# A change to a kernel

A Trainium2 kernel in raw Bass. Each change is traced through the code before it is run; then its result is given, and at the end why.

## The inputs

From the reference program:

~~~python
D_MODEL = 2048
BATCH = 1
SEQ = 512
DEPTH = 1
CHUNK = 64
HEAD_DIM = 128
SWA_Q_HEADS = 8
SWA_KV_HEADS = 2
SWA_GROUP = SWA_Q_HEADS // SWA_KV_HEADS
WINDOW = 128
WINDOW_CHUNKS = WINDOW // CHUNK
FOX_HEADS = 8
Q_BLOCK = 128
ROPE_THETA = 10000.0
D_FF = ((8 * D_MODEL // 3 + 255) // 256) * 256
EPS = 1e-6
NEG_INF = -1e30
SWA_Q_W = SWA_Q_HEADS * HEAD_DIM
SWA_KV_W = SWA_KV_HEADS * HEAD_DIM
FOX_W = FOX_HEADS * HEAD_DIM
IN_WIDTHS = (SWA_Q_W, SWA_KV_W, SWA_KV_W, FOX_W, FOX_W, FOX_W, FOX_HEADS, D_MODEL, D_MODEL)
IN_TOTAL = sum(IN_WIDTHS)
kernel_name = 'hybrid_swa_sink_fox_swiglu_adaln_block'
_drawn_inputs = setup_inputs
def setup_inputs(seed: int = 0) -> dict:
    key = jax.random.key(seed)
    ks = jax.random.split(key, 20)
    L, D = DEPTH, D_MODEL
    def nrm(k, shape, scale):
        return jax.random.normal(k, shape, jnp.float32) * scale
    return {
        'x': nrm(ks[0], (BATCH, SEQ, D), 1.0),
        'c': nrm(ks[1], (BATCH, D), 1.0),
        'w_ada': nrm(ks[2], (L, D, 6 * D), 0.5 * D ** -0.5),
        'b_ada': nrm(ks[3], (L, 6 * D), 0.01),
        'norm1_w': 1.0 + nrm(ks[4], (L, D), 0.02),
        'w_in': nrm(ks[5], (L, D, IN_TOTAL), D ** -0.5),
        'b_forget': 1.0 + nrm(ks[6], (L, FOX_HEADS), 0.5),
        'swa_q_norm_w': 1.0 + nrm(ks[7], (L, HEAD_DIM), 0.02),
        'swa_k_norm_w': 1.0 + nrm(ks[8], (L, HEAD_DIM), 0.02),
        'swa_sinks': nrm(ks[9], (L, SWA_Q_HEADS), 0.5),
        'fox_q_norm_w': 1.0 + nrm(ks[10], (L, HEAD_DIM), 0.02),
        'fox_k_norm_w': 1.0 + nrm(ks[11], (L, HEAD_DIM), 0.02),
        'w_o_swa': nrm(ks[12], (L, SWA_Q_W, D), SWA_Q_W ** -0.5),
        'w_o_fox': nrm(ks[13], (L, FOX_W, D), FOX_W ** -0.5),
        'w_out': nrm(ks[14], (L, D, D), D ** -0.5),
        'norm2_w': 1.0 + nrm(ks[15], (L, D), 0.02),
        'w_ffn_in': nrm(ks[16], (L, D, 2 * D_FF), D ** -0.5),
        'w_ffn_out': nrm(ks[17], (L, D_FF, D), D_FF ** -0.5),
    }
def setup_inputs(seed=0):
    import zlib
    import numpy as np
    out = dict(_drawn_inputs(seed))
    spreads = {}
    factors = {'b_ada': 5.848,
     'norm1_w': 8.0,
     'swa_q_norm_w': 8.0,
     'swa_k_norm_w': 8.0,
     'swa_sinks': 8.0,
     'fox_q_norm_w': 8.0,
     'fox_k_norm_w': 8.0,
     'norm2_w': 8.0}
    for name, (base, spread) in spreads.items():
        noise = np.random.default_rng([zlib.crc32(name.encode()), seed]).standard_normal(out[name].shape)
        drawn = base * np.exp(spread * noise) if base else spread * noise
        out[name] = __import__('jax').numpy.asarray(drawn.astype(out[name].dtype))
    for name, factor in factors.items():
        out[name] = (out[name] * factor).astype(out[name].dtype)
    return out
~~~

## The kernel

This version passes the check below. Parts that the changes do not touch are left out, as marked.

~~~python
from contextlib import ExitStack
import numpy as np
import concourse.bass as bass
from concourse import mybir
P = 128
ALU = mybir.AluOpType
ACT = mybir.ActivationFunctionType
F32 = mybir.dt.float32
F32R = mybir.dt.float32r
D = 2048
S = 512
TB = S // P
KD = D // P
DH = 128
HQ = 8
KVH = 2
GROUP = HQ // KVH
CHUNK = 64
DFF = ((8 * D // 3 + 255) // 256) * 256
EPS = 1e-6
NEG = -1e30
SCALE = DH ** -0.5
# ... lines 23 to 30 left out
IN_TOTAL = G0 + 2 * D
UK = 4
UN = 2 * P
RING = 4
LEAD = 3
GK = 2
G_N = KD // GK
F_R = G_N
A_R, A_N, A_I = F_R + KD // UK, 8, HQ
B_R, B_N, B_I = A_R + A_N * A_I, 8, HQ
C_R, C_N, C_I = B_R + B_N * B_I, 4, D // UN
D_R, D_N, D_I = C_R + C_N * C_I, 8, D // UN // 2
E_R, E_N, E_I = D_R + D_N * D_I, 24, DFF // (UK * P)
STEP = KD // UK
ADA0_STEPS = 2 * D // UN
ADA_A, ADA_C = ADA0_STEPS, ADA0_STEPS + 2 * A_I
ADA_D = ADA_C + C_I
F_U = STEP * ADA0_STEPS
A_U = F_U + KD // UK
B_U = A_U + 2 * A_N * A_I
C_U = B_U + B_N * B_I
D_U = C_U + 2 * C_N * C_I
E_U = D_U + 2 * D_N * D_I
CONST_W = P + 3 * S + 2 * P + HQ
# ... lines 55 to 67 left out
def build_block(nc, x, c, w_ada, b_ada, norm1_w, w_in, b_forget, swa_q_norm_w, swa_k_norm_w,
                swa_sinks, fox_q_norm_w, fox_k_norm_w, w_o_swa, w_o_fox, w_out, norm2_w,
                w_ffn_in, w_ffn_out, consts, out):
    with ExitStack() as ctx:
        def sem(name):
            return ctx.enter_context(nc.semaphore(name))
        T = 4 * S
        arena_base = (nc.sbuf_base + 31) // 32 * 32
        arena_bytes = nc.sbuf_usable_end - arena_base
        def at(name, offset, cols, dt=F32):
            assert offset + 4 * cols <= arena_bytes, (name, offset, cols)
            return nc.alloc_sbuf_tensor_at(name, [P, cols], dt, offset=arena_base + offset)
        H = 0
        STORE = H + 2 * KD * T
        RAW = STORE + 36 * T
        WHI = RAW + RING * 4 * UK * UN
        WLO = WHI + RING * 4 * UK * UN
        SMALL = WLO + RING * 4 * UK * UN
        FORGET = SMALL + 2560
        TAB = FORGET + 2 * T
        WORK = TAB + 2 * T
# ... lines 89 to 92 left out
        w_hi = at("w_hi", WHI, RING * UK * UN, F32R)
        w_lo = at("w_lo", WLO, RING * UK * UN, F32R)
# ... lines 95 to 97 left out
        g_raw = at("g_raw", STORE + 2 * TB * 4 * D, 2 * GK * 4 * P)
# ... lines 99 to 106 left out
        x2 = at("x2", STORE, KD * S)
# ... lines 108 to 127 left out
        ident, ones, mod, bada, vec = (small[n] for n in ("ident", "ones", "mod", "bada", "vec"))
        cact, a1, a2, wy, wx = (small[n] for n in ("cact", "a1", "a2", "wy", "wx"))
        sinks, sel, bf, eps, ss, rr = (small[n] for n in ("sinks", "sel", "bf", "eps", "ss", "rr"))
        colraw, rowmax, negmax, rowsum = (small[n] for n in ("colraw", "rowmax", "negmax", "rowsum"))
        esink, rinv, sinkcol = (small[n] for n in ("esink", "rinv", "sinkcol"))
        fq_rows = at("fq_rows", FORGET, S, F32R)
        fk_rows = at("fk_rows", FORGET + T, S, F32R)
# ... lines 135 to 148 left out
        BW = TAB + T + 8 * P
        logits = at("logits", BW, 10 * P)
        pt = at("pt", BW + 40 * P, 10 * P)
        o_rows = at("o_rows", BW + 40 * P, S)
        gst = at("gst", BW + 80 * P, 2 * S)
        q_fox = at("q_fox", BW + 40 * P, S)
        fq_head = at("fq_head", BW + 40 * P + T, S, F32R)
        q_swa = at("q_swa", BW + 80 * P + T, S)
        gates = at("gates", W4, 4 * S)
        fz = at("fz", STORE + 4 * T, 4 * S)
        bank = [ctx.enter_context(nc.psum_tensor(f"bank{b}", [P, S], F32)) for b in range(8)]
        x_fm = nc.dram_tensor("x_fm", [KD, P, S], F32).ap()
        gate_fm = nc.dram_tensor("gate_fm", [2 * KD, P, S], F32).ap()
        raw_landed = [sem(f"raw_landed{s}") for s in range(RING)]
        hi_done, lo_done, unit_done = sem("hi_done"), sem("lo_done"), sem("unit_done")
        ada_mac, ada_summed, ada_cols = sem("ada_mac"), sem("ada_summed"), sem("ada_cols")
# ... lines 165 to 172 left out
        x_turned, xt_copied, x_spilled, xn_ready = (
            sem("x_turned"), sem("xt_copied"), sem("x_spilled"), sem("xn_ready"))
        h_full, h_hi_done, h_ready = sem("h_full"), sem("h_hi_done"), sem("h_ready")
        act_evicted = sem("act_evicted")
        tab_landed, vec_zeroed, y_rooted, x_rooted = sem("tab_landed"), sem("vec_zeroed"), sem("y_rooted"), sem("x_rooted")
        sink_set, sumsq_zero, a1_step = sem("sink_set"), sem("sumsq_zero"), sem("a1_step")
        f_act, f_dve = sem("f_act"), sem("f_dve")
        y_posts, y_stats, y_chain = sem("y_posts"), sem("y_stats"), sem("y_chain")
        x_posts, x_stats, x_chain = sem("x_posts"), sem("x_stats"), sem("x_chain")
        masks_landed = sem("masks_landed")
        q_copied, fq_done = sem("q_copied"), sem("fq_done")
        s_done, s_stats, negmax_done, p_done, sums_added, rinv_done = (
            sem("s_done"), sem("s_stats"), sem("negmax_done"), sem("p_done"), sem("sums_added"), sem("rinv_done"))
# ... lines 186 to 193 left out
        g_act, u_mul, u_hi_done, u_ready = sem("g_act"), sem("u_mul"), sem("u_hi_done"), sem("u_ready")
        acc_done = sem("acc_done")
# ... lines 196 to 206 left out
        def tile(t, n, width=S):
            if isinstance(n, int):
                return t[:, n * width:(n + 1) * width]
            return t[:, bass.ds(n * width, width)]
        def col(t, n, k=1):
            return t[:, n:n + k] if isinstance(n, int) else t[:, bass.ds(n, k)]
        def unit(t, u):
            return t[:, (u % RING) * UK * UN:(u % RING + 1) * UK * UN]
# ... lines 215 to 220 left out
        after = {id(a): b for a, b in zip((ph_f, ph_a, ph_b, ph_c, ph_d),
                                          (ph_a, ph_b, ph_c, ph_d, ph_e))}
        def ahead(ph, i, j, last):
            j += LEAD
            if j < ph["n"]:
                return ph, i, j
            if not last:
                return ph, i + 1, j - ph["n"]
            if ph is ph_e:
                return None
            return after[id(ph)], 0, j - ph["n"]
        def numbers(ph, i, j):
            k = 2 if ph["ada"] is not None else 1
            u = ph["u"] + k * j
            return ph["r"] + ph["n"] * i + j, u % RING, u // RING + i * (k * ph["n"] // RING)
        def each(eng, n, body):
            if n > 1:
                with eng.Fori(0, n - 1) as i:
                    body(i, False)
            body(n - 1, True)
        fox_blocks = [list(range(qb + 1)) for qb in range(TB)]
        swa_blocks = [list(range(max(qb - 1, 0), qb + 1)) for qb in range(TB)]
        def starts(blocks):
            n, got = 0, []
            for b in blocks:
                got.append(n)
                n += len(b)
            return got
# ... lines 249 to 265 left out
            def load(u, src, width=UN):
                dst = unit(w_raw, u).rearrange("p (k n) -> p k n", k=UK)
                sp.dma_start(dst[:, :, 0:width], src).then_inc(raw_landed[u % RING], 32)
            def load_pair(u, kq, col0, col1):
                dst = unit(w_raw, u).rearrange("p (k n) -> p k n", k=UK)
                for t, c0 in enumerate((col0, col1)):
                    sp.dma_start(dst[:, :, t * P:(t + 1) * P],
                                 w_in_k[:, kq * UK:(kq + 1) * UK, bass.ds(c0, P)]).then_inc(raw_landed[u % RING], 16)
            def load_ada(u, kq, c0):
                load(u, w_ada_k[:, kq * UK:(kq + 1) * UK, bass.ds(c0, UN)])
            def split(r):
                sp.wait_ge(lo_done, r + 1)
            def summed(a):
                sp.wait_ge(ada_mac, UK * (a + 1))
# ... lines 280 to 286 left out
            def load_first(p, slot):
                k0 = p * GK
                rows = w_in_k[:, k0:k0 + GK, KA0:KA0 + 4 * P] if isinstance(p, int) else \
                    w_in_k[:, bass.ds(k0, GK), KA0:KA0 + 4 * P]
                sp.dma_start(g_raw[:, slot * GK * 4 * P:(slot + 1) * GK * 4 * P].rearrange("p (k n) -> p k n", k=GK),
                             rows).then_inc(g_landed[slot], 16)
# ... lines 293 to 363 left out
        def _(pe):
            def gemm(r, slot, hi, lo, k0, banks, first, last, ready=None, reads=None, ks=range(UK)):
                if ks[0] == 0:
                    pe.wait_ge(lo_done, r + 1)
                whi, wlo = unit(w_hi, slot), unit(w_lo, slot)
                for k in ks:
                    if ready is not None:
                        pe.wait_ge(ready, reads(k0 + k))
                    for t, b in enumerate(banks):
                        cols = slice(k * UN + t * P, k * UN + (t + 1) * P)
                        first_k, last_k = first and k == 0, last and k == UK - 1
                        xh, xl = tile(hi, k0 + k), tile(lo, k0 + k)
                        nc.tensor.matmul(bank[b][:], lhsT=whi[:, cols], rhs=xh, start=first_k, stop=False)
                        nc.tensor.matmul(bank[b][:], lhsT=whi[:, cols], rhs=xl, start=False, stop=False)
                        mm = nc.tensor.matmul(bank[b][:], lhsT=wlo[:, cols], rhs=xh, start=False, stop=last_k)
                if ks[-1] == UK - 1:
                    mm.then_inc(unit_done, 1)
            def cols_of_step(s):
                pe.wait_ge(ada_summed, s + 3)
                pe.wait_ge(col_copied, s + 1)
                for t in range(2):
                    mm = nc.tensor.matmul(bank[4][:, t:t + 1], lhsT=ada_sum[:, t * P:(t + 1) * P],
                                          rhs=ones[:, 0:1], start=True, stop=True)
                mm.then_inc(ada_cols, 1)
# ... lines 388 to 425 left out
            def y_post(y, evicted):
                pe.wait_ge(act_evicted, evicted)
                pe.wait_ge(y_stats, y + 1)
                nc.tensor.matmul(bank[6][:], lhsT=ones[:], rhs=tile(sq, 0), start=True, stop=True)
                for tb in range(TB):
                    mm = nc.tensor.transpose(bank[7][:, tb * P:(tb + 1) * P],
                                             sq[:, S + tb * P:S + (tb + 1) * P], ident[:])
                mm.then_inc(y_posts, 1)
# ... lines 434 to 460 left out
            def probabilities(blocks, where, n):
                pe.wait_ge(p_done, n)
                for b in range(sum(len(x) for x in blocks)):
                    bk, cb = where[b]
                    mm = nc.tensor.transpose(bank[bk][:, cb * P:(cb + 1) * P], logits[:, b * P:(b + 1) * P], ident[:])
                mm.then_inc(p_turned, 1)
            def weighted_values(blocks, v0, n):
                pe.wait_ge(pt_act, n)
                pe.wait_ge(pt_dve, n)
                for qb, b0 in enumerate(starts(blocks)):
                    for m, kb in enumerate(blocks[qb]):
                        v = val[:, bass.ds(v0 + kb * P, P)]
                        mm = nc.tensor.matmul(bank[4][:, qb * P:(qb + 1) * P],
                                              lhsT=pt[:, (b0 + m) * P:(b0 + m + 1) * P], rhs=v,
                                              start=m == 0, stop=m == len(blocks[qb]) - 1)
                mm.then_inc(pv_done, 1)
            def turn_output(n):
                pe.wait_ge(o_scaled, n)
                for qb in range(TB):
                    mm = nc.tensor.transpose(bank[5][:, qb * P:(qb + 1) * P], o_rows[:, qb * P:(qb + 1) * P], ident[:])
                mm.then_inc(o_turned, 1)
            pe.wait_ge(y_stats, KVH + HQ + 1)
            pe.wait_ge(col_copied, ADA_C + 1)
            with pe.Fori(0, B_I) as h:
                for j in range(B_N):
# ... lines 486 to 521 left out
                    if j == 7:
                        pe.wait_ge(o_ready, 2 * h + 3)
                        turn_output(2 * h + 2)
            pe.wait_ge(act_evicted, 34)
            with pe.Fori(0, C_I) as i:
                pe.wait_ge(o_ready, 2 * HQ + 2)
                for j in range(C_N):
                    if j == 0:
                        pe.wait_ge(m_step, 6 * i + 2)
                    if j == 2:
                        pe.wait_ge(act_evicted, 35)
                        pe.wait_ge(m_step, 6 * i + 4)
                    hi, lo = ((oa_hi, oa_lo), (of_hi, of_lo))[j // 2]
# ... lines 535 to 545 left out
                         m_ready if j < 4 else None, lambda k: k + 3)
                    if j in (2, 6):
                        cols_of_step(ADA_D + 2 * i + j // 4)
            pe.wait_ge(x2_summed, KD + 2)
            pe.wait_ge(col_copied, ADA_D + 2 * D_I + 1)
            nc.tensor.matmul(bank[4][:], lhsT=ones[:], rhs=sumsq[:], start=True, stop=True).then_inc(r2_sum, 1)
            with pe.Fori(0, E_I) as i:
                waits = [(acc_done, 7, 8), (acc_done, 8, 8), (act_evicted, 36, 2), (u_mul, 2, 4),
                         (act_evicted, 37, 2), (u_mul, 4, 4)] + [(acc_done, 9 + n, 8) for n in range(6)]
                def banks_free(q):
                    s0, n0, step0 = waits[q]
                    pe.wait_ge(s0, i * step0 + n0)
                    return ((2, 3), (0, 1))[q % 2]
                for q in range(4):
                    banks = banks_free(q)
                    for j in range(4 * q, 4 * q + 4):
                        gemm(E_R + E_N * i + j, E_R + j, h_hi, h_lo, UK * (j % 4), banks, j % 4 == 0,
                             j % 4 == 3, h_ready if q == 0 else None, lambda k: KD + k + 3)
                for ks in ((0, 1), (2, 3)):
                    for q in (4, 5):
                        j = 12 + q
                        banks = banks_free(q) if ks[0] == 0 else ((2, 3), (0, 1))[q % 2]
                        gemm(E_R + E_N * i + j, E_R + j, u_hi, u_lo, 0, banks, True, True, u_ready,
                             lambda k: i * UK + k + 1, ks)
                for q in range(6, 12):
                    j = 12 + q
                    gemm(E_R + E_N * i + j, E_R + j, u_hi, u_lo, 0, banks_free(q), True, True)
            for m in range(TB * TB):
                n4, tb = m // TB, m % TB
                if tb == 0:
                    pe.wait_ge(acc_done, 8 * E_I + (2 * n4 + 2 if n4 == 0 else 8))
                if m >= 8:
                    pe.wait_ge((out_copied_a, out_copied_d)[m % 2], (m - 8) // 2 + 1)
                for q in range(TB):
                    f0 = (n4 * TB + q) * S + tb * P
                    mm = nc.tensor.transpose(bank[(m + 4) % 8][:, q * P:(q + 1) * P], x2[:, f0:f0 + P], ident[:])
                mm.then_inc(o_block_turned, 1)
        @block.scalar
        def _(act):
            def split(ph, i, j, last):
                at_ = ahead(ph, i, j, last)
                if at_ is None:
                    return
                r, slot, use = numbers(*at_)
                act.wait_ge(raw_landed[slot], use * 32 + 32)
                if not isinstance(r, int) or r >= RING:
                    act.wait_ge(unit_done, r - RING + 1)
                ws = numbers(at_[0], 0, at_[2])[0] % RING
                n = P if at_[0] is ph_f else UN
                view = [unit(t, s).rearrange("p (k n) -> p k n", k=UK)[:, :, 0:n]
                        for t, s in ((w_raw, slot), (w_hi, ws))]
                nc.scalar.activation(view[1], view[0], ACT.Copy).then_inc(hi_done, 1)
            def copy_cols(s):
                act.wait_ge(ada_cols, s + 2)
                act.wait_ge(mod_ready, s + 1)
                nc.scalar.activation(colraw[:], bank[4][:, 0:2], ACT.Copy).then_inc(col_copied, 1)
# ... lines 602 to 621 left out
            def h_tile(n, k, t, src, a, b, whole):
                act.wait_ge(h_ready, n + 1)
                nc.scalar.activation(tile(whole, t), src, ACT.Identity, scale=a, bias=b).then_inc(h_full, 1)
                act.wait_ge(h_full, n + 1)
                nc.scalar.activation(tile(h_hi, k), tile(whole, t), ACT.Copy).then_inc(h_hi_done, 1)
            with act.Fori(0, G_N // 4) as i:
                for q in range(4):
                    p = 4 * i + q
                    act.wait_ge(g_landed[q % 2], 32 * i + 16 * (q // 2) + 16)
                    nc.scalar.activation(unit(w_hi, q), g_raw[:, (q % 2) * UK * UN:(q % 2 + 1) * UK * UN],
                                         ACT.Copy).then_inc(hi_done, 1)
                    copy_cols(2 * p)
                    copy_cols(2 * p + 1)
# ... lines 635 to 639 left out
            def y_evict(y, b):
                nc.scalar.activation(tile(sq, 0), bank[b][:], ACT.Square)
                nc.scalar.activation(tile(rot, y), bank[b][:], ACT.Copy)
                nc.scalar.activation(tile(sq, 1), bank[b + 1][:], ACT.Copy).then_inc(act_evicted, 1)
            def y_roots(y):
                act.wait_ge(y_posts, y + 1)
                nc.scalar.activation(tile(rs, 0), bank[6][:], ACT.Sqrt, bias=eps[:], scale=1.0 / DH).then_inc(y_rooted, 1)
                nc.scalar.activation(tile(val, y), bank[7][:], ACT.Copy).then_inc(y_stats, 1)
            for j in range(LEAD):
                split(ph_f, 0, j - LEAD, False)
            act.wait_ge(unit_done, G_N)
            y_evict(0, 2)
            for j in range(4):
                split(ph_f, 0, j, True)
                if j == 1:
                    y_roots(0)
                    y_evict(1, 0)
            act.wait_ge(unit_done, F_R + 4)
            act.wait_ge(tab_landed, 16 * 5)
            nc.scalar.activation(fz[0:HQ, 0:S], bank[5][0:HQ, :], ACT.Identity, bias=bf[0:HQ, :]).then_inc(act_evicted, 1)
            def forget():
                act.wait_ge(f_dve, 1)
                nc.scalar.activation(fz[0:HQ, 2 * S:3 * S], fz[0:HQ, S:2 * S], ACT.Exp).then_inc(f_act, 1)
                act.wait_ge(f_act, 1)
                nc.scalar.activation(fz[0:HQ, 3 * S:4 * S], fz[0:HQ, 2 * S:3 * S], ACT.Ln,
                                     bias=ones[0:HQ, 0:1]).then_inc(f_act, 1)
            forget()
            def heads(i, last):
                for j in range(A_N):
                    split(ph_a, i, j, last)
                    if j == 1:
                        act.wait_ge(x_chain, 4 * i + 4)
                        act.wait_ge(y_chain, 6 * i + 6)
                        y_roots(i + 1)
                    if j == 3:
                        copy_cols(ADA_A + 2 * i)
                    if j == 4:
                        act.wait_ge(unit_done, A_R + A_N * i + 4)
                        nc.scalar.activation(tile(sq, 0), bank[2][:], ACT.Square)
                        nc.scalar.activation(tile(sq, 1), bank[3][:], ACT.Square)
                        nc.scalar.activation(tile(qf, i), bank[2][:], ACT.Copy)
                        nc.scalar.activation(tile(kf, i), bank[3][:], ACT.Copy).then_inc(act_evicted, 1)
                    if j == 5:
                        act.wait_ge(x_posts, i + 1)
                        act.wait_ge(y_chain, 6 * i + 12)
                        for t in range(2):
                            nc.scalar.activation(tile(rs, t), bank[4 + t][:], ACT.Sqrt, bias=eps[:],
                                                 scale=1.0 / DH).then_inc(x_stats if t else x_rooted, 1)
                    if j == 7:
                        copy_cols(ADA_A + 2 * i + 1)
                act.wait_ge(unit_done, A_R + A_N * i + 8)
                y_evict(i + KVH, 0)
            each(act, A_I, heads)
            act.wait_ge(x_chain, 4 * A_I + 4)
            act.wait_ge(y_chain, 6 * (KVH + HQ - 1))
            y_roots(KVH + HQ - 1)
            def exponentials(blocks, n, h=None):
                act.wait_ge(negmax_done, n)
                for qb, b0 in enumerate(starts(blocks)):
                    w = slice(b0 * P, (b0 + len(blocks[qb])) * P)
                    ex = nc.scalar.activation(logits[:, w], logits[:, w], ACT.Exp, bias=negmax[:, qb:qb + 1],
                                              accum_out=rowsum[:, qb:qb + 1])
                if h is not None:
                    ex = nc.scalar.activation(esink[:], negmax[:], ACT.Exp, bias=sinkcol[:])
                ex.then_inc(p_done, 1)
            def gate(b, n):
                for t in range(2):
                    g = nc.scalar.activation(tile(gst, t), bank[b + t][:], ACT.Sigmoid)
                g.then_inc(act_evicted, 1)
            def head_pair(h, last):
                for j in range(B_N):
# ... lines 711 to 733 left out
            def merge(i, last):
                for j in range(C_N):
                    split(ph_c, i, j, last)
                    if j == 2:
                        copy_cols(ADA_C + i)
                act.wait_ge(m_step, 6 * i + 12)
                for t in range(2):
                    nc.scalar.activation(tile(h_hi, 2 * i + t), tile(gates, t), ACT.Copy).then_inc(m_hi_done, 1)
            each(act, C_I, merge)
            def project(i, last):
                for j in range(D_N):
                    split(ph_d, i, j, last)
                    if j in (3, 7):
                        copy_cols(ADA_D + 2 * i + j // 4)
                    if j == 4:
                        squares(2 * i)
                squares(2 * i + 1)
            def squares(d):
                act.wait_ge(x2_done, 2 * d + 6)
                act.wait_ge(x2_summed, 2 * d + 2)
                for t in range(2):
                    nc.scalar.activation(tile(sq2, t), tile(x2, 2 * d + t), ACT.Square).then_inc(x2_squared, 1)
# ... lines 756 to 786 left out
        def _(dve):
            v = nc.vector
            def split(ph, i, j, last):
                at_ = ahead(ph, i, j, last)
                if at_ is None:
                    return
                r, slot, use = numbers(*at_)
                dve.wait_ge(hi_done, r + 1)
                ws = numbers(at_[0], 0, at_[2])[0] % RING
                n = P if at_[0] is ph_f else UN
                raw, hi, lo = [unit(t, s).rearrange("p (k n) -> p k n", k=UK)[:, :, 0:n]
                               for t, s in ((w_raw, slot), (w_hi, ws), (w_lo, ws))]
                v.tensor_tensor(lo, raw, hi.bitcast(F32), ALU.subtract).then_inc(lo_done, 1)
                p, ii, jj = at_
                if p["ada"] is not None:
                    acc = ada_acc if p is ph_a else ada_acc2
                    mac(p["ada"] + p["n"] // STEP * ii + jj // STEP, jj % STEP, p["u"] + 2 * jj + 1,
                        ii * (2 * p["n"] // RING), acc, jj // STEP % 2, p is not ph_a)
            def mac(s, kq, u, uses, accs, s_set, strict):
                dve.wait_ge(raw_landed[u % RING], (u // RING + uses) * 32 + 32)
                w = unit(w_raw, u)
                for k in range(UK):
                    acc = accs[:, (2 * s_set + k % 2) * UN:(2 * s_set + k % 2 + 1) * UN]
                    wk, ck = w[:, k * UN:(k + 1) * UN], cact[:, kq * UK + k:kq * UK + k + 1]
                    if kq == 0 and k < 2:
                        if k == 0:
                            dve.wait_ge(ada_summed, s + (2 if strict else 1))
                        v.tensor_scalar(acc, wk, ck, None, ALU.mult).then_inc(ada_mac, 1)
                    else:
                        dve.wait_ge(ada_mac, s * STEP * UK + kq * UK + k - 1)
                        v.scalar_tensor_tensor(out=acc, in0=wk, scalar=ck, in1=acc, op0=ALU.mult,
                                               op1=ALU.add).then_inc(ada_mac, 1)
            v.memset(vecrows[:], 0.0).then_inc(vec_zeroed, 1)
            v.memset(eps[:], EPS)
            v.memset(ones[:], 1.0).then_inc(ones_set, 1)
            dve.wait_ge(vecs_turned, 1)
            v.tensor_copy(vec[:], bank[5][:, 0:64]).then_inc(vecs_copied, 1)
            v.tensor_copy(bada[:], bank[5][:, P:P + 6 * KD]).then_inc(vecs_copied, 1)
            dve.wait_ge(vecs_copied, 2)
            n0 = 3 * KD
            v.tensor_scalar(wy[:, 0:KVH], ones[:, 0:KVH], vec[:, n0 + 1:n0 + 2], None, ALU.mult)
            v.tensor_scalar(wy[:, KVH:KVH + HQ], ones[:, 0:HQ], vec[:, n0:n0 + 1], SCALE, ALU.mult, ALU.mult)
# ... lines 829 to 833 left out
            for tb in range(TB):
                v.tensor_scalar(diag[:, tb * P:(tb + 1) * P], ident[:], rr[:, tb:tb + 1], None,
                                ALU.mult).then_inc(diag_ready, 1)
            dve.wait_ge(cact_done, 1)
            with dve.Fori(0, G_N // 4) as i:
                for q in range(4):
                    p = 4 * i + q
                    for j in range(2 * STEP):
                        mac(2 * p + j // STEP, j % STEP, j, 2 * p, ada_acc, j // STEP, False)
                        if j == STEP - 1:
                            dve.wait_ge(hi_done, p + 1)
                            v.tensor_tensor(unit(w_lo, q), g_raw[:, (q % 2) * UK * UN:(q % 2 + 1) * UK * UN],
                                            unit(w_hi, q).bitcast(F32), ALU.subtract).then_inc(lo_done, 1)
            for j in range(LEAD):
                split(ph_f, 0, j - LEAD, False)
            def y_norm(y):
                hd, r0, tmp = tile(rot, y), tile(rs, 0), tile(rs, 1)
                n = 6 * y
                half = DH // 2
                dve.wait_ge(y_rooted, y + 1)
                v.reciprocal(r0, r0).then_inc(y_chain, 1)
                dve.wait_ge(y_chain, n + 1)
                v.scalar_tensor_tensor(out=hd, in0=hd, scalar=col(wy, y), in1=r0, op0=ALU.mult,
                                       op1=ALU.mult).then_inc(y_chain, 1)
                dve.wait_ge(y_chain, n + 2)
                v.tensor_tensor(tmp[0:half], hd[half:DH], sin[half:DH, :], ALU.mult).then_inc(y_chain, 1)
                v.tensor_tensor(tmp[half:DH], hd[0:half], sin[0:half, :], ALU.mult).then_inc(y_chain, 1)
                dve.wait_ge(y_chain, n + 4)
                v.tensor_tensor(hd, hd, cos[:], ALU.mult).then_inc(y_chain, 1)
                dve.wait_ge(y_chain, n + 5)
                v.tensor_tensor(hd, hd, tmp, ALU.add).then_inc(y_chain, 1)
            for j in range(4):
                split(ph_f, 0, j, True)
                if j == 2:
                    dve.wait_ge(tab_landed, 16 * 5)
                    y_norm(0)
            f = [fz[0:HQ, n * S:(n + 1) * S] for n in range(4)]
            dve.wait_ge(act_evicted, 3)
            v.scalar_tensor_tensor(out=f[1], in0=f[0], scalar=-1.0, in1=f[0], op0=ALU.mult,
                                   op1=ALU.min).then_inc(f_dve, 1)
            dve.wait_ge(f_act, 2)
            v.scalar_tensor_tensor(out=f[2], in0=f[0], scalar=0.0, in1=f[3], op0=ALU.min,
                                   op1=ALU.subtract).then_inc(f_dve, 1)
            dve.wait_ge(f_dve, 2)
            v.memset(f[0], 1.0).then_inc(f_dve, 1)
            dve.wait_ge(f_dve, 3)
            v.tensor_tensor_scan(f[1], f[0], f[2], 0.0, ALU.mult, ALU.add).then_inc(f_dve, 1)
            v.memset(fq_rows[:].bitcast(F32), 0.0)
            v.memset(fk_rows[:].bitcast(F32), 0.0).then_inc(f_dve, 1)
            dve.wait_ge(f_dve, 5)
            for r0 in (64, 96):
                v.memset(fq_rows[r0:r0 + HQ, :].bitcast(F32), 1.0)
            for r0 in (0, 32):
                v.memset(fk_rows[r0:r0 + HQ, :].bitcast(F32), 1.0)
            v.tensor_copy(fq_rows[0:HQ, :], f[1]).then_inc(f_dve, 1)
            dve.wait_ge(f_dve, 6)
            v.tensor_tensor(f[2], f[1], fq_rows[0:HQ, :].bitcast(F32), ALU.subtract).then_inc(f_dve, 1)
            dve.wait_ge(f_dve, 7)
            v.tensor_copy(fq_rows[32:32 + HQ, :], f[2])
            v.tensor_scalar(fk_rows[64:64 + HQ, :], fq_rows[0:HQ, :].bitcast(F32), -1.0, None, ALU.mult)
            v.tensor_scalar(fk_rows[96:96 + HQ, :], f[2], -1.0, None, ALU.mult).then_inc(f_dve, 1)
            def heads(i, last):
                for j in range(A_N):
                    split(ph_a, i, j, last)
                    if j == 1:
                        y_norm(i + 1)
                    if j == 5:
                        for t, hd in enumerate((qf, kf)):
                            dve.wait_ge((x_rooted, x_stats)[t], i + 1)
                            v.reciprocal(tile(rs, t), tile(rs, t)).then_inc(x_chain, 1)
                        for t, hd in enumerate((qf, kf)):
                            dve.wait_ge(x_chain, 4 * i + 4 + t + 1)
                            v.scalar_tensor_tensor(out=tile(hd, i), in0=tile(hd, i), scalar=wx[:, t:t + 1],
                                                   in1=tile(rs, t), op0=ALU.mult, op1=ALU.mult).then_inc(x_chain, 1)
            each(dve, A_I, heads)
            y_norm(KVH + HQ - 1)
            def masked(blocks, where, mask, n, stats, h=None):
                if h is not None:
                    dve.wait_ge(sink_set, h + 1)
# ... lines 913 to 922 left out
                if h is None:
                    v.tensor_scalar(negmax[:], rowmax[:], -1.0, None, ALU.mult).then_inc(negmax_done, 1)
                else:
                    v.tensor_scalar(negmax[:], rowmax[:], sinkcol[:], -1.0, ALU.max, ALU.mult).then_inc(negmax_done, 1)
            def scale_output(n):
                dve.wait_ge(pv_done, n)
                dve.wait_ge(rinv_done, n)
                v.tensor_tensor(o_rows[:].rearrange("p (q d) -> p q d", q=TB),
                                bank[4][:].rearrange("p (q d) -> p q d", q=TB),
                                rinv[:].rearrange("p (q a) -> p q a", a=1).to_broadcast([P, TB, P]),
                                ALU.mult).then_inc(o_scaled, 1)
            def low_output(dst, hi, n):
                dve.wait_ge(o_hi_done, n)
                v.tensor_tensor(dst, bank[5][:], hi.bitcast(F32), ALU.subtract).then_inc(o_ready, 1)
# ... lines 937 to 968 left out
                def gated(t4, b):
                    v.tensor_tensor(tile(gates, t4), bank[b][:], tile(gates, t4), ALU.mult).then_inc(m_step, 1)
# ... lines 971 to 988 left out
            def residual(i, q):
                d = 2 * i + q
                dve.wait_ge(unit_done, D_R + D_N * i + 4 * q + 4)
                dve.wait_ge(xr_landed[q], 16 * i + 16)
                for t in range(2):
                    v.scalar_tensor_tensor(out=tile(x2, 2 * d + t), in0=bank[(2, 0)[q] + t][:],
                                           scalar=col(mod, 2 * KD + 2 * d + t), in1=tile(xr, 2 * q + t),
                                           op0=ALU.mult, op1=ALU.add).then_inc(x2_done, 1)
            def project(i, last):
                for j in range(D_N):
                    split(ph_d, i, j, last)
                    if j == 4:
                        residual(i, 0)
                residual(i, 1)
# ... lines 1003 to 1010 left out
            for k in range(KD):
                if k >= 2:
                    dve.wait_ge(h_full, KD + k - 1)
                v.tensor_tensor(tile(h2_t, k % 2), tile(x2, k), r2[:], ALU.mult).then_inc(h2_scaled, 1)
            def ffn(i, last):
                for j in range(E_N):
                    split(ph_e, i, j, last)
                    if j in (8, 16):
                        dve.wait_ge(unit_done, E_R + E_N * i + j)
                        dve.wait_ge(act_evicted, 2 * i + 36 + (j - 8) // 8)
                        for t in range(2):
                            v.tensor_tensor(tile(u_full, t), bank[t][:], tile(sg, t), ALU.mult).then_inc(u_mul, 1)
                        for t in range(2):
                            n = (j - 8) // 4 + t
                            dve.wait_ge(u_hi_done, 4 * i + n + 1)
                            v.tensor_tensor(tile(u_lo, n), tile(u_full, t), tile(u_hi, n).bitcast(F32),
                                            ALU.subtract).then_inc(u_ready, 1)
                    if j > 16:
                        accumulate(i, j - 17)
                accumulate(i, 7)
            def accumulate(i, q):
                dve.wait_ge(unit_done, E_R + E_N * i + 17 + q)
                for t in range(2):
                    n = 2 * q + t
                    ins = v.scalar_tensor_tensor(out=tile(x2, n), in0=bank[(2, 0)[q % 2] + t][:],
                                                 scalar=mod[:, 5 * KD + n:5 * KD + n + 1], in1=tile(x2, n),
                                                 op0=ALU.mult, op1=ALU.add)
                ins.then_inc(acc_done, 1)
            each(dve, E_I, ffn)
            for m in range(TB * TB):
                if m % 2 == 1:
# ... lines 1042 to 1046 left out
        def _(pool):
# ... lines 1048 to 1057 left out
            def step(s, accs, s_set, ct):
                pool.wait_ge(ada_mac, s * (STEP * UK) + STEP * UK)
                pool.wait_ge(ada_cols, s + 1)
                even, odd = (accs[:, (2 * s_set + n) * UN:(2 * s_set + n + 1) * UN] for n in range(2))
                g.tensor_tensor(ada_sum[:], even, odd, ALU.add).then_inc(ada_summed, 1)
                pool.wait_ge(col_copied, s + 2)
                g.tensor_tensor(col(mod, ct, 2), colraw[:], col(bada, ct, 2), ALU.add).then_inc(mod_ready, 1)
            pool.wait_ge(x_spilled, 16 * 4)
            pool.wait_ge(r_copied, 1)
            def low(k, t, kk, fl):
                pool.wait_ge(h_hi_done, k + 1)
                g.tensor_tensor(tile(h_lo, kk), tile(fl, t), tile(h_hi, kk).bitcast(F32),
                                ALU.subtract).then_inc(h_ready, 1)
            with pool.Fori(0, G_N) as i:
                for t in range(2):
                    g.tensor_tensor(tile(xn, 2 * i + t), tile(xn, 2 * i + t), rbc[:], ALU.mult).then_inc(xn_ready, 1)
                step(2 * i, ada_acc, 0, 2 * i + KD)
                pool.wait_ge(mod_ready, 2 * i + 2)
                g.tensor_tensor(col(a1, 2 * i, 2), col(mod, 2 * i + KD, 2), ones[:, 0:2], ALU.add).then_inc(a1_step, 1)
                pool.wait_ge(a1_step, i + 1)
                g.tensor_tensor(col(a1, 2 * i, 2), col(a1, 2 * i, 2), col(vec, 2 * i + KD, 2),
                                ALU.mult).then_inc(scale_ready, 1)
                step(2 * i + 1, ada_acc, 1, 2 * i)
                for t in range(2):
                    low(2 * i + t, t, 2 * i + t, full)
            with pool.Fori(0, A_I) as i:
                for q in range(2):
                    step(ADA_A + 2 * i + q, ada_acc, q, 2 * ADA_A + 4 * i + 2 * q)
            pool.wait_ge(y_chain, 6 * (KVH + HQ))
            pool.wait_ge(x_chain, 4 * HQ + 4)
            c0 = P + 2 * S
            pool.dma_start(foxmask[:], consts[:, c0:c0 + S]).then_inc(masks_landed, 16)
# ... lines 1090 to 1092 left out
            def spills(h, last):
                for q in range(2):
                    pool.wait_ge(act_evicted, 2 * h + 20 + q)
                    pool.dma_start(gate_fm[bass.ds(2 * h + q * KD, 2)].rearrange("k p s -> p k s"),
                                   gst[:].rearrange("p (k s) -> p k s", k=2)).then_inc(gate_spilled, 16)
                if not last:
                    pool.wait_ge(o_turned, 2 * h + 4)
                    g.tensor_copy(q_fox[:], tile(qf, h + 1)).then_inc(q_copied, 1)
                    pool.wait_ge(gate_spilled, 32 * h + 32)
                    g.tensor_copy(q_swa[:], tile(rot, h + 1 + KVH)).then_inc(q_copied, 1)
# ... lines 1103 to 1114 left out
            def add_squares(d):
                for t in range(2):
                    pool.wait_ge(x2_squared, 2 * d + t + 1)
                    pool.wait_ge(x2_summed, 2 * d + t + 2)
                    g.tensor_tensor(sumsq[:], sumsq[:], tile(sq2, t), ALU.add).then_inc(x2_summed, 1)
# ... lines 1120 to 1130 left out
_INS = ["x", "c", "w_ada", "b_ada", "norm1_w", "w_in", "b_forget", "swa_q_norm_w", "swa_k_norm_w",
        "swa_sinks", "fox_q_norm_w", "fox_k_norm_w", "w_o_swa", "w_o_fox", "w_out", "norm2_w",
        "w_ffn_in", "w_ffn_out"]
def kernel(**inputs):
# ... lines 1135 to 1138 left out
    for name in _INS:
        a = np.ascontiguousarray(inputs[name])
        arrays[f"in_{name}"] = a
        args.append(nc.dram_tensor(f"in_{name}", a.shape, mybir.dt.from_np(a.dtype), kind="ExternalInput").ap())
    table = shape_constants()
    arrays["in_consts"] = table
    args.append(nc.dram_tensor("in_consts", table.shape, F32, kind="ExternalInput").ap())
    args.append(nc.dram_tensor("out", (1, S, D), F32, kind="ExternalOutput").ap())
# ... lines 1147 to 1150 left out
~~~

## The check

Each version is built for the chip and then run in the instruction-level simulator with its race detector on. The run must end, and the outputs must be finite and agree with the reference within bounds. A version can fail by a data race, a semaphore race, a deadlock, NaN or inf, wrong values, a read of memory that it has not written, or a refusal by the build. The simulator fills memory that was never written with NaN and refuses most reads of bytes that still belong to an earlier tile.

## Change 1, to the kernel above

~~~diff
--- before.py
+++ after.py
@@ -155,7 +155,7 @@
         fq_head = at("fq_head", BW + 40 * P + T, S, F32R)
         q_swa = at("q_swa", BW + 80 * P + T, S)
         gates = at("gates", W4, 4 * S)
-        fz = at("fz", STORE + 4 * T, 4 * S)
+        fz = at("fz", FORGET, 2 * S)
         bank = [ctx.enter_context(nc.psum_tensor(f"bank{b}", [P, S], F32)) for b in range(8)]
         x_fm = nc.dram_tensor("x_fm", [KD, P, S], F32).ap()
         gate_fm = nc.dram_tensor("gate_fm", [2 * KD, P, S], F32).ap()
@@ -176,7 +176,7 @@
         act_evicted = sem("act_evicted")
         tab_landed, vec_zeroed, y_rooted, x_rooted = sem("tab_landed"), sem("vec_zeroed"), sem("y_rooted"), sem("x_rooted")
         sink_set, sumsq_zero, a1_step = sem("sink_set"), sem("sumsq_zero"), sem("a1_step")
-        f_act, f_dve = sem("f_act"), sem("f_dve")
+        f_act, f_dve, rows_zeroed = sem("f_act"), sem("f_dve"), sem("rows_zeroed")
         y_posts, y_stats, y_chain = sem("y_posts"), sem("y_stats"), sem("y_chain")
         x_posts, x_stats, x_chain = sem("x_posts"), sem("x_stats"), sem("x_chain")
         masks_landed = sem("masks_landed")
@@ -549,13 +549,16 @@
             pe.wait_ge(x2_summed, KD + 2)
             pe.wait_ge(col_copied, ADA_D + 2 * D_I + 1)
             nc.tensor.matmul(bank[4][:], lhsT=ones[:], rhs=sumsq[:], start=True, stop=True).then_inc(r2_sum, 1)
+            def ffn_banks(q):
+                return (((2, 3), (0, 1))[q % 2] if q < 4 else ((4, 5), (6, 7), (2, 3), (0, 1))[q % 4])
             with pe.Fori(0, E_I) as i:
                 waits = [(acc_done, 7, 8), (acc_done, 8, 8), (act_evicted, 36, 2), (u_mul, 2, 4),
-                         (act_evicted, 37, 2), (u_mul, 4, 4)] + [(acc_done, 9 + n, 8) for n in range(6)]
+                         (acc_done, 5, 8), (acc_done, 6, 8), (act_evicted, 37, 2), (u_mul, 4, 4)] + [
+                         (acc_done, 9 + n, 8) for n in range(4)]
                 def banks_free(q):
                     s0, n0, step0 = waits[q]
                     pe.wait_ge(s0, i * step0 + n0)
-                    return ((2, 3), (0, 1))[q % 2]
+                    return ffn_banks(q)
                 for q in range(4):
                     banks = banks_free(q)
                     for j in range(4 * q, 4 * q + 4):
@@ -564,7 +567,7 @@
                 for ks in ((0, 1), (2, 3)):
                     for q in (4, 5):
                         j = 12 + q
-                        banks = banks_free(q) if ks[0] == 0 else ((2, 3), (0, 1))[q % 2]
+                        banks = banks_free(q) if ks[0] == 0 else ffn_banks(q)
                         gemm(E_R + E_N * i + j, E_R + j, u_hi, u_lo, 0, banks, True, True, u_ready,
                              lambda k: i * UK + k + 1, ks)
                 for q in range(6, 12):
@@ -573,7 +576,7 @@
             for m in range(TB * TB):
                 n4, tb = m // TB, m % TB
                 if tb == 0:
-                    pe.wait_ge(acc_done, 8 * E_I + (2 * n4 + 2 if n4 == 0 else 8))
+                    pe.wait_ge(acc_done, 8 * E_I + (6 if n4 == 0 else 8))
                 if m >= 8:
                     pe.wait_ge((out_copied_a, out_copied_d)[m % 2], (m - 8) // 2 + 1)
                 for q in range(TB):
@@ -656,14 +659,12 @@
                     y_evict(1, 0)
             act.wait_ge(unit_done, F_R + 4)
             act.wait_ge(tab_landed, 16 * 5)
-            nc.scalar.activation(fz[0:HQ, 0:S], bank[5][0:HQ, :], ACT.Identity, bias=bf[0:HQ, :]).then_inc(act_evicted, 1)
+            act.wait_ge(f_dve, 1)
+            nc.scalar.activation(fz[0:HQ, S:2 * S], bank[5][0:HQ, :], ACT.Identity, bias=bf[0:HQ, :]).then_inc(act_evicted, 1)
             def forget():
-                act.wait_ge(f_dve, 1)
-                nc.scalar.activation(fz[0:HQ, 2 * S:3 * S], fz[0:HQ, S:2 * S], ACT.Exp).then_inc(f_act, 1)
-                act.wait_ge(f_act, 1)
-                nc.scalar.activation(fz[0:HQ, 3 * S:4 * S], fz[0:HQ, 2 * S:3 * S], ACT.Ln,
-                                     bias=ones[0:HQ, 0:1]).then_inc(f_act, 1)
-            forget()
+                for n, (f, b) in enumerate(((ACT.Exp, 0.0), (ACT.Ln, ones[0:HQ, 0:1]))):
+                    act.wait_ge((f_dve, f_act)[n], 2 - n)
+                    nc.scalar.activation(fz[0:HQ, 0:S], fz[0:HQ, 0:S], f, bias=b).then_inc(f_act, 1)
             def heads(i, last):
                 for j in range(A_N):
                     split(ph_a, i, j, last)
@@ -685,6 +686,8 @@
                         for t in range(2):
                             nc.scalar.activation(tile(rs, t), bank[4 + t][:], ACT.Sqrt, bias=eps[:],
                                                  scale=1.0 / DH).then_inc(x_stats if t else x_rooted, 1)
+                    if j == 3 and last:
+                        forget()
                     if j == 7:
                         copy_cols(ADA_A + 2 * i + 1)
                 act.wait_ge(unit_done, A_R + A_N * i + 8)
@@ -819,6 +822,12 @@
             v.memset(vecrows[:], 0.0).then_inc(vec_zeroed, 1)
             v.memset(eps[:], EPS)
             v.memset(ones[:], 1.0).then_inc(ones_set, 1)
+            v.memset(fq_rows[:].bitcast(F32), 0.0)
+            v.memset(fk_rows[:].bitcast(F32), 0.0).then_inc(rows_zeroed, 1)
+            dve.wait_ge(rows_zeroed, 1)
+            for r0 in (64, 96):
+                v.memset(fq_rows[r0:r0 + HQ, :].bitcast(F32), 1.0)
+            v.memset(fk_rows[32:32 + HQ, :].bitcast(F32), 1.0).then_inc(f_dve, 1)
             dve.wait_ge(vecs_turned, 1)
             v.tensor_copy(vec[:], bank[5][:, 0:64]).then_inc(vecs_copied, 1)
             v.tensor_copy(bada[:], bank[5][:, P:P + 6 * KD]).then_inc(vecs_copied, 1)
@@ -840,10 +849,6 @@
                     p = 4 * i + q
                     for j in range(2 * STEP):
                         mac(2 * p + j // STEP, j % STEP, j, 2 * p, ada_acc, j // STEP, False)
-                        if j == STEP - 1:
-                            dve.wait_ge(hi_done, p + 1)
-                            v.tensor_tensor(unit(w_lo, q), g_raw[:, (q % 2) * UK * UN:(q % 2 + 1) * UK * UN],
-                                            unit(w_hi, q).bitcast(F32), ALU.subtract).then_inc(lo_done, 1)
             for j in range(LEAD):
                 split(ph_f, 0, j - LEAD, False)
             def y_norm(y):
@@ -867,36 +872,35 @@
                 if j == 2:
                     dve.wait_ge(tab_landed, 16 * 5)
                     y_norm(0)
-            f = [fz[0:HQ, n * S:(n + 1) * S] for n in range(4)]
-            dve.wait_ge(act_evicted, 3)
-            v.scalar_tensor_tensor(out=f[1], in0=f[0], scalar=-1.0, in1=f[0], op0=ALU.mult,
-                                   op1=ALU.min).then_inc(f_dve, 1)
-            dve.wait_ge(f_act, 2)
-            v.scalar_tensor_tensor(out=f[2], in0=f[0], scalar=0.0, in1=f[3], op0=ALU.min,
-                                   op1=ALU.subtract).then_inc(f_dve, 1)
-            dve.wait_ge(f_dve, 2)
-            v.memset(f[0], 1.0).then_inc(f_dve, 1)
-            dve.wait_ge(f_dve, 3)
-            v.tensor_tensor_scan(f[1], f[0], f[2], 0.0, ALU.mult, ALU.add).then_inc(f_dve, 1)
-            v.memset(fq_rows[:].bitcast(F32), 0.0)
-            v.memset(fk_rows[:].bitcast(F32), 0.0).then_inc(f_dve, 1)
-            dve.wait_ge(f_dve, 5)
-            for r0 in (64, 96):
-                v.memset(fq_rows[r0:r0 + HQ, :].bitcast(F32), 1.0)
-            for r0 in (0, 32):
-                v.memset(fk_rows[r0:r0 + HQ, :].bitcast(F32), 1.0)
-            v.tensor_copy(fq_rows[0:HQ, :], f[1]).then_inc(f_dve, 1)
-            dve.wait_ge(f_dve, 6)
-            v.tensor_tensor(f[2], f[1], fq_rows[0:HQ, :].bitcast(F32), ALU.subtract).then_inc(f_dve, 1)
-            dve.wait_ge(f_dve, 7)
-            v.tensor_copy(fq_rows[32:32 + HQ, :], f[2])
-            v.tensor_scalar(fk_rows[64:64 + HQ, :], fq_rows[0:HQ, :].bitcast(F32), -1.0, None, ALU.mult)
-            v.tensor_scalar(fk_rows[96:96 + HQ, :], f[2], -1.0, None, ALU.mult).then_inc(f_dve, 1)
+            f0, z = fz[0:HQ, 0:S], fz[0:HQ, S:2 * S]
+            def forget():
+                dve.wait_ge(f_act, 2)
+                v.scalar_tensor_tensor(out=z, in0=z, scalar=0.0, in1=f0, op0=ALU.min,
+                                       op1=ALU.subtract).then_inc(f_dve, 1)
+                dve.wait_ge(f_dve, 3)
+                v.tensor_tensor_scan(f0, z, z, 0.0, ALU.add, ALU.min).then_inc(f_dve, 1)
+                dve.wait_ge(f_dve, 4)
+                v.tensor_copy(fk_rows[0:HQ, :], f0).then_inc(f_dve, 1)
+                dve.wait_ge(f_dve, 5)
+                hi = fk_rows[0:HQ, :].bitcast(F32)
+                v.tensor_tensor(fq_rows[32:32 + HQ, :], f0, hi, ALU.subtract)
+                v.tensor_scalar(fk_rows[64:64 + HQ, :], hi, -1.0, None, ALU.mult).then_inc(f_dve, 1)
+                dve.wait_ge(f_dve, 6)
+                v.tensor_scalar(fk_rows[96:96 + HQ, :], fq_rows[32:32 + HQ, :].bitcast(F32), -1.0, None, ALU.mult)
+                v.tensor_copy(fq_rows[0:HQ, :], hi).then_inc(f_dve, 1)
+                dve.wait_ge(f_dve, 7)
+                v.memset(fk_rows[0:HQ, :].bitcast(F32), 1.0).then_inc(f_dve, 1)
             def heads(i, last):
                 for j in range(A_N):
                     split(ph_a, i, j, last)
                     if j == 1:
                         y_norm(i + 1)
+                    if j == 2 and last:
+                        dve.wait_ge(act_evicted, 3)
+                        v.scalar_tensor_tensor(out=f0, in0=z, scalar=-1.0, in1=z, op0=ALU.mult,
+                                               op1=ALU.min).then_inc(f_dve, 1)
+                    if j == 4 and last:
+                        forget()
                     if j == 5:
                         for t, hd in enumerate((qf, kf)):
                             dve.wait_ge((x_rooted, x_stats)[t], i + 1)
@@ -1032,7 +1036,7 @@
                 dve.wait_ge(unit_done, E_R + E_N * i + 17 + q)
                 for t in range(2):
                     n = 2 * q + t
-                    ins = v.scalar_tensor_tensor(out=tile(x2, n), in0=bank[(2, 0)[q % 2] + t][:],
+                    ins = v.scalar_tensor_tensor(out=tile(x2, n), in0=bank[(4, 6, 2, 0)[q % 4] + t][:],
                                                  scalar=mod[:, 5 * KD + n:5 * KD + n + 1], in1=tile(x2, n),
                                                  op0=ALU.mult, op1=ALU.add)
                 ins.then_inc(acc_done, 1)
@@ -1068,9 +1072,12 @@
                 pool.wait_ge(h_hi_done, k + 1)
                 g.tensor_tensor(tile(h_lo, kk), tile(fl, t), tile(h_hi, kk).bitcast(F32),
                                 ALU.subtract).then_inc(h_ready, 1)
-            with pool.Fori(0, G_N) as i:
+            def pair(i, q):
                 for t in range(2):
                     g.tensor_tensor(tile(xn, 2 * i + t), tile(xn, 2 * i + t), rbc[:], ALU.mult).then_inc(xn_ready, 1)
+                pool.wait_ge(hi_done, i + 1)
+                g.tensor_tensor(unit(w_lo, q), g_raw[:, (q % 2) * UK * UN:(q % 2 + 1) * UK * UN],
+                                unit(w_hi, q).bitcast(F32), ALU.subtract).then_inc(lo_done, 1)
                 step(2 * i, ada_acc, 0, 2 * i + KD)
                 pool.wait_ge(mod_ready, 2 * i + 2)
                 g.tensor_tensor(col(a1, 2 * i, 2), col(mod, 2 * i + KD, 2), ones[:, 0:2], ALU.add).then_inc(a1_step, 1)
@@ -1080,6 +1087,9 @@
                 step(2 * i + 1, ada_acc, 1, 2 * i)
                 for t in range(2):
                     low(2 * i + t, t, 2 * i + t, full)
+            with pool.Fori(0, G_N // 4) as i4:
+                for q in range(4):
+                    pair(4 * i4 + q, q)
             with pool.Fori(0, A_I) as i:
                 for q in range(2):
                     step(ADA_A + 2 * i + q, ada_acc, q, 2 * ADA_A + 4 * i + 2 * q)
~~~

### Trace

1. Hunks in order.
- `fz` moves from `STORE + 4 * T` (4*S columns) to `FORGET` (2*S columns), the bytes of `fq_rows` and `fk_rows`.
- Semaphore `rows_zeroed` is added.
- PE FFN: `ffn_banks`, a new `waits` list, and a tail wait of 6 instead of 2.
- ACT: the bank-5 eviction writes `fz[0:HQ, S:2*S]` after `f_dve` 1; `forget` becomes in-place and runs at `j == 3` of the last head.
- DVE: the row memsets move to the front; the `w_lo` subtraction leaves the first loop; the forget chain is split over `j == 2` and `j == 4` of the last head; `accumulate` reads banks `(4, 6, 2, 0)[q % 4]`.
- Pool: `pair(i, q)` takes over the `w_lo` subtraction; the loop becomes `Fori(0, G_N // 4)` times four.

2. Aliasing of `fz`. T = 4*512 = 2048 bytes. `fz[:, 0:S]` covers FORGET..FORGET+2047, which is `fq_rows`; `fz[:, S:2*S]` covers `fk_rows`. Thus `f0` is `fq_rows[0:8]` and `z` is `fk_rows[0:8]`, in float32. Two columns of S end exactly at TAB. The early owner of these bytes, if any, would be in left-out allocation lines.

3. Initial rows. Both tensors are zeroed; the second memset raises `rows_zeroed`, and DVE is a strict FIFO, so the wait covers both. Rows 64 and 96 of fq and 32 of fk become 1; `f_dve` = 1. ACT's `act.wait_ge(f_dve, 1)` comes before its write of `z`, so the zeroing cannot land over the logits.

4. Forget chain values. At DVE `j == 2`, `act_evicted` 3 orders the read of z; f0 = min(-z, z) = -|z|, `f_dve` 2. ACT waits `(f_dve, f_act)[n], 2 - n`: `f_dve` 2 for Exp, then `f_act` 1 for Ln with bias 1; `f_act` 2. DVE waits `f_act` 2: z = min(z,0) - f0, which is log-sigmoid, `f_dve` 3.

5. Does the new scan still sum? The old operands, mult by 1 then add, show the state form: op0 with data0, op1 with data1. The new state is min(state + z, z). Since z <= 0 and the state starts at 0 and stays <= 0, state + z <= z, rounding included. The running sum is unchanged; `f_dve` 4.

6. Splitting the rows. `fk_rows[0:8]` takes the rounded high part over z, already consumed (`f_dve` 5). Then fq[32:40] = f0 - hi and fk[64:72] = -hi (6). After that wait fk[96:104] = -fq[32:40], and fq[0:8] = hi overwrites f0 after its last reader (7). Last, fk[0:8] = 1 (8). The old layout was fq (hi, lo, 1, 1) and fk (1, 1, -hi, -lo): identical. Rounding lo before negation gives the same magnitude. The final `f_dve` is 8, as before.

7. Engine legality there. `tensor_tensor` inputs f0 and hi both start at partition 0, and the scan's two inputs are the same z. The Trainium skill's Vector page flags two SBUF inputs starting in different quadrants; none do. An output in quadrant 1 is like the old `tensor_copy(fq_rows[32:...], f[2])`.

8. Can the later forget stall ACT and DVE? In head 7, ACT at j=3 waits for DVE at j=2. DVE at j=2 needs `hi_done` from ACT's j=2 split, and `y_rooted` 9 from ACT's `y_roots(8)` at j=1; both are issued earlier. DVE at j=4 needs ACT j=3 forget, itself after `copy_cols(ADA_A + 14)`. That step's MACs are units jj 0..3, finished at DVE j=0. There is no cycle. Does any consumer need the rows before head 7? The PE lines that consume them are left out; the Pool's `x_chain` 4*HQ+4 wait before phase B is reached only after this DVE chain.

9. FFN banks. q=0..3 use (2,3),(0,1),(2,3),(0,1); q=4..11 use (4,5),(6,7),(2,3),(0,1) twice. `accumulate(i, q')` with q' = q-4 reads 4,6,2,0 repeated: a match. The `acc_done` base is 8, as the old q=0 wait 7+8i stands for previous q'=6: 8+8(i-1)+7.
- q=4: previous user q'=4, 8i+5. Matches.
- q=5: 8i+6. Matches.
- q=6: banks 2,3 last held gate q=2, `act_evicted` 37+2i.
- q=7: banks 0,1 held up q=3, `u_mul` 4+4i.
- q=8..11: 9..12+8i for q'=0..3.

10. First trip, bank 4: it holds the `r2_sum` product. Could q=4 overwrite it unread? Wait 5 is met by the base alone. But q=0 already waited `h_ready`, whose tiles come from `h2_scaled` using `r2`, so bank 4 was read. Banks 5 to 7 belonged to attention, whose `o_ready` and `m_step` waits PE passed earlier.

11. Tail. DFF = 5632, E_I = 11. m=0..3 use banks 4..7, last read by q'=4 and q'=5 of trip 10: 8+80+6 = 8*11+6, the new constant. x2 tiles 0..3 are done at 2, so they are covered. m=4..7 use banks 0..3 after +8.

12. `lo_done` now has two incrementers: Pool for r=0..7, DVE from r=8. Can DVE's ninth come before Pool's eighth? DVE's r=8 split waits `hi_done` 9. ACT issues that after its first loop, whose `copy_cols(15)` waits `mod_ready` 16. `pool.wait_ge(mod_ready, 2 * i + 2)` right after step 2i shows base 1, so 16 means Pool's step 14 has completed, in pair 7 behind the eighth subtraction. On Pool each core works in order and completion takes all eight, so that earlier subtraction is complete. The increments are ordered; no wait can be met by the wrong one.

13. Pool operands. `unit(w_lo, q)` is 4*256 = 1024 columns; the g_raw slot is 2*4*128 = 1024. All SBUF; float32r output on Pool already occurs in `low`. The operands are per-partition, so the skill's warning about Q7 cores reading another core's partitions does not apply. Reuse of a `w_lo` slot at p=4 follows `hi_done` 5, the same gate as DVE's old write.

14. Does the moved subtraction close a cycle? Pool pair i waits `hi_done` i+1. ACT's pass i needs `g_landed` and its own pass i-1, which needs Pool steps 2i-2 and 2i-1, both in pair i-1 before this wait. The g_raw slot for i was freed by pair i-2. The old subtraction sat after step 2p's MACs; the new one depends only on steps to 2p-1. Part of SP's and PE's first loop is left out, but anything waiting for lo p already tolerated a later event. DVE loses only its `hi_done` wait; its MACs remain bounded by `raw_landed` and `ada_summed`.

15. Pool loop. `i = 4 * i4 + q` over i4 = 0,1 gives 0..7 in order, and `step`, `low` and `a1` receive the old indices. DVE forms p the same way.

16. Forecast: no fault is found in the printed lines. The riskiest new access is the shared `lo_done` with Pool's `w_lo` write, closed by `act.wait_ge(mod_ready, s + 1)` ahead of `hi_done` 9. The remaining doubt is a left-out early tenant of FORGET or a left-out wait on `f_dve`. A pass is expected.

Verdict before the run: it passes the check (chance of passing: 83 in 100).

### Result

The version passed the check.

## Why change 1 passed

A near version failed with a data race:

~~~text
RaceCondition: Single-core race (core 0)
WRITE(fq_rows_79) without proper synchronization with prior op WRITE(fq_rows_79) which is DVE instruction #4, but this WRITE is only synchronized with DVE instructions through #0.
Prior Instruction I-4756 : DVE Memset out=[dt.float32@fq_rows_79_set:[[512, 128], [1, 512]]] mode=Const constant=0 
Current Instruction I-4757 : DVE Memset out=[dt.float32@fq_rows_79_set+32768:[[512, 8], [1, 512]]] mode=Const constant=1065353216 
~~~

From that version to this one:

~~~diff
--- before.py
+++ after.py
@@ -177,5 +177,5 @@
         tab_landed, vec_zeroed, y_rooted, x_rooted = sem("tab_landed"), sem("vec_zeroed"), sem("y_rooted"), sem("x_rooted")
         sink_set, sumsq_zero, a1_step = sem("sink_set"), sem("sumsq_zero"), sem("a1_step")
-        f_act, f_dve = sem("f_act"), sem("f_dve")
+        f_act, f_dve, rows_zeroed = sem("f_act"), sem("f_dve"), sem("rows_zeroed")
         y_posts, y_stats, y_chain = sem("y_posts"), sem("y_stats"), sem("y_chain")
         x_posts, x_stats, x_chain = sem("x_posts"), sem("x_stats"), sem("x_chain")
@@ -824,7 +824,8 @@
             v.memset(ones[:], 1.0).then_inc(ones_set, 1)
             v.memset(fq_rows[:].bitcast(F32), 0.0)
+            v.memset(fk_rows[:].bitcast(F32), 0.0).then_inc(rows_zeroed, 1)
+            dve.wait_ge(rows_zeroed, 1)
             for r0 in (64, 96):
                 v.memset(fq_rows[r0:r0 + HQ, :].bitcast(F32), 1.0)
-            v.memset(fk_rows[:].bitcast(F32), 0.0)
             v.memset(fk_rows[32:32 + HQ, :].bitcast(F32), 1.0).then_inc(f_dve, 1)
             dve.wait_ge(vecs_turned, 1)
~~~

The easiest break was in the row setup moved to the front of the DVE program. `v.memset(fq_rows[:].bitcast(F32), 0.0)` covers all partitions. A few instructions later `v.memset(fq_rows[r0:r0 + HQ, :].bitcast(F32), 1.0)` rewrites rows 64 to 71 of the same tensor.

What keeps it right is `.then_inc(rows_zeroed, 1)` on the fk zeroing, followed by `dve.wait_ge(rows_zeroed, 1)` ahead of the ones. The Vector queue is in order, so this completion covers both zeroings, and also the fk zeroing before `fk_rows[32:32 + HQ, :]`.

The near version lacked that wait. Its message names I-4756, the constant 0 memset over 128 partitions, against I-4757 at +32768. That is 64 rows of 512, so row 64, with constant 1065353216 (1.0). I-4757 was synchronized with DVE only through #0, while the prior op was #4.

The deciding rule comes from the message: issue order on the Vector engine does not by itself order two overlapping writes. In the kernel before the change, `dve.wait_ge(f_dve, 5)` stood between zeros and ones.

`act.wait_ge(f_dve, 1)` likewise keeps the logits off rows still being zeroed.

On a chip. No chip run of this version is shown, and a pass in the simulator leaves that open.

The trace in hindsight. The forecast was right. Step 3 decided it: it names the `rows_zeroed` increment and says that the wait, which the near version lacked, covers both zeroings, though step 16 ranked the shared `lo_done` as riskier.

The recount agrees on `f_dve` 1 to 8, the bank order 4, 6, 2, 0, the tail 8 + 80 + 6 = 94, 1024 columns, and `mod_ready` 16 before `hi_done` 9.

Steps resting on left-out lines: 2 (early tenant of FORGET), 8 (PE readers of the rows), 10 (r2 read from bank 4, last readers of banks 5 to 7), 13 (who frees a `w_lo` slot) and 14 (SP and PE in the first loop). The pass settles those doubts for the simulator only.

To carry over. When buffer initialisation is moved or merged on one engine, check that a semaphore wait or an explicit drain stands between a whole-tensor memset and each later write to part of it, because the race detector does not accept queue order alone.
